# A change to a kernel

A Trainium2 kernel in Tile. Each change is traced through the code before it is run; then its result is given, and at the end why.

## The inputs

From the reference program:

~~~python
D_MODEL = 1024
BATCH = 1
SEQ = 512
DEPTH = 2
CHUNK = 64
Q_BLOCK = 128
N_MEM = 256
N_A_LAYERS = DEPTH // 2
N_B_LAYERS = DEPTH - N_A_LAYERS
EPS = 1e-6
M_HEADS = 4
M_HEAD_DIM = D_MODEL // M_HEADS
M_WIDTH = M_HEADS * M_HEAD_DIM
CONV_W = 4
B_HEADS = 8
QK_NOPE = 128
QK_ROPE = 64
QK_HEAD = QK_NOPE + QK_ROPE
V_HEAD = 128
B_WIDTH = B_HEADS * V_HEAD
Q_LORA = 384
KV_LORA = 256
ROPE_THETA = 10000.0
MEM_HEADS = 4
MEM_HEAD_DIM = 128
MEM_WIDTH = MEM_HEADS * MEM_HEAD_DIM
A_IN = 2 * M_WIDTH + 3 * M_WIDTH + 2 * M_HEADS + 2 * MEM_WIDTH
B_IN = Q_LORA + B_WIDTH + 2 * MEM_WIDTH
A_MIX = M_WIDTH + MEM_WIDTH
B_MIX = B_WIDTH + MEM_WIDTH
kernel_name = "yoco_mlstm_mla_memory_trunk"
~~~

The reference program's inputs, by name, type and shape:

~~~text
x: float32 [1, 512, 1024]
mem: float32 [1, 256, 1024]
positions: int32 [1, 512]
a_norm: float32 [1, 1024]
a_w_in: float32 [1, 1024, 6152]
a_conv_w: float32 [1, 4, 2048]
a_conv_b: float32 [1, 2048]
a_ig_bias: float32 [1, 4]
a_fg_bias: float32 [1, 4]
a_h_norm: float32 [1, 1024]
a_w_out: float32 [1, 1536, 1024]
b_norm: float32 [1, 1024]
b_w_in: float32 [1, 1024, 2432]
b_q_lat_norm: float32 [1, 384]
b_w_q_up: float32 [1, 384, 1536]
b_q_gain: float32 [1, 192]
b_w_out: float32 [1, 1536, 1024]
kv_norm: float32 [1024]
w_kv_a: float32 [1024, 320]
kv_lat_norm: float32 [256]
w_kv_b: float32 [256, 2048]
k_gain: float32 [192]
mem_norm: float32 [1024]
mem_w_kv: float32 [2, 1024, 1024]
mem_q_gain: float32 [2, 128]
mem_k_gain: float32 [2, 128]
~~~

## The kernel

This version passes the check below.

~~~python
from contextlib import ExitStack
import concourse.bass as bass
import concourse.tile as tile
from concourse import mybir
from concourse._compat import with_exitstack
from concourse.masks import make_identity
F32 = mybir.dt.float32
F32R = mybir.dt.float32r
I32 = mybir.dt.int32
BF16 = mybir.dt.bfloat16
AF = mybir.ActivationFunctionType
ALU = mybir.AluOpType
AX = mybir.AxisListType
P = 128
S = 512
NT = 4
D = 1024
KT = 8
NM = 256
EPS = 1e-6
_PV = {}
_n = 0
for _name, _w in (("an", 8), ("bn", 8), ("kvn", 8), ("mn", 8), ("cw", 64), ("cb", 16), ("hn", 8),
                  ("qlg", 3), ("kvlg", 2), ("mqg", 2), ("mkg", 2), ("qgn", 1), ("kgn", 1), ("gb", 1),
                  ("qgr", 64), ("kgr", 64), ("inv", 32)):
    _PV[_name] = _n
    _n += _w
NPV = _n
NS2 = 6
ROUND = 1.5 * 2.0 ** 23
TURN = (5.112087819725275e-08, 3.2437010161333668e-12, -2.4743378162384033e-05, -1.0299422801979132e-09)
TWO_PI = (6.283203125, -1.7881393432617188e-05, 6.357301909411278e-08)
PI = 3.1415925
def weave(main, side, plan=()):
    for i, _ in enumerate(main):
        for _ in range(plan[i] if i < len(plan) else 1):
            next(side, None)
    for _ in side:
        pass
def chain(*gens):
    for g in gens:
        yield from g
def drain(g):
    for _ in g:
        pass
@with_exitstack
def trunk(ctx: ExitStack, tc: tile.TileContext, pv_d, pos_d, x_d, memT_d, wmem_d, wg_d, wa_d, woa_d,
          wkva_d, wql_d, wb_d, wkvb_d, wqup_d, wob_d, out_d):
    nc = tc.nc
    V, A, G, PE = nc.vector, nc.scalar, nc.gpsimd, nc.tensor
    cp = ctx.enter_context(tc.tile_pool(name="cp", bufs=1))
    wp = ctx.enter_context(tc.tile_pool(name="wp", bufs=1))
    sp = ctx.enter_context(tc.tile_pool(name="sp", bufs=1))
    dp = ctx.enter_context(tc.tile_pool(name="dp", bufs=1, space=bass.MemoryType.DRAM))
    pp = ctx.enter_context(tc.tile_pool(name="pp", bufs=1, space=bass.MemoryType.PSUM))
    cnt = [0]
    def nm(s):
        cnt[0] += 1
        return f"{s}_{cnt[0]}"
    def st(shape, tag, bufs=1, dt=F32):
        return sp.tile(shape, dt, tag=tag, bufs=bufs, name=nm(tag))
    def tiny(shape, dt=F32):
        return sp.tile(shape, dt, tag="tiny", bufs=40, name=nm("tiny"))
    def s2(shape=(P, 512)):
        return st(list(shape), "s2", NS2)
    def acc(shape=(P, 512)):
        return pp.tile(list(shape), F32, tag="acc", bufs=4, name=nm("acc"))
    def att(shape=(P, 512)):
        return pp.tile(list(shape), F32, tag="att", bufs=2, name=nm("att"))
    def tps(shape=(P, 512)):
        return pp.tile(list(shape), F32, tag="tp", bufs=2, name=nm("tp"))
    pv = cp.tile([P, NPV], F32, name="pv")
    pos = cp.tile([P, NT], I32, name="pos")
    ident = cp.tile([P, P], F32, name="ident")
    mhalf = cp.tile([P, 16], F32, name="mhalf")
    one = cp.tile([P, 1], F32, name="one")
    make_identity(nc, ident)
    G.memset(mhalf, -0.5)
    G.memset(one, 1.0)
    warm = cp.tile([P, 1], F32, name="warm")
    A.activation(warm, one, AF.Exp)
    wps = tps([P, P])
    for _ in range(20):
        PE.transpose(wps, ident, ident)
    def col(name, i=0):
        o = _PV[name] + i
        return pv[:, o:o + 1]
    def split(hi, lo, src, scale=None, eng=V):
        if scale is None:
            A.activation(hi, src, AF.Copy)
            eng.tensor_tensor(out=lo, in0=src, in1=hi.bitcast(F32), op=ALU.subtract)
        else:
            A.activation(hi, src, AF.Identity, scale=scale)
            V.scalar_tensor_tensor(out=lo, in0=src, scalar=scale, in1=hi.bitcast(F32),
                                   op0=ALU.mult, op1=ALU.subtract)
    on_pool = iter(())
    def load(src, nk, ncol, gain=None, pieces=1, raw=None):
        n = nk * ncol
        if raw is None:
            raw = wp.tile([P, 1024], F32, tag="wr", bufs=2, name=nm("wr"))
            nc.sync.dma_start(raw[:, :n], src)
        hi = wp.tile([P, 1024], F32R, tag="wh", bufs=2, name=nm("wh"))
        lo = wp.tile([P, 1024], F32R, tag="wl", bufs=2, name=nm("wl"))
        r3 = raw[:, :n].rearrange("p (k c) -> p k c", k=nk)
        if gain is not None:
            G.tensor_tensor(out=r3, in0=r3, in1=gain.unsqueeze(2).broadcast_to([P, nk, ncol]), op=ALU.mult)
        for i in range(pieces):
            ps_ = slice(i * n // pieces, (i + 1) * n // pieces)
            split(hi[:, ps_], lo[:, ps_], raw[:, ps_], eng=G if next(on_pool, False) else V)
        return (hi[:, :n].rearrange("p (k c) -> p k c", k=nk), lo[:, :n].rearrange("p (k c) -> p k c", k=nk))
    def prod(items, start, stop):
        left = {}
        for it in items:
            left[id(it[0])] = left.get(id(it[0]), 0) + 1
        seen = set()
        for ps, a_, w_, lhs in items:
            for x in a_:
                PE.matmul(ps, x if lhs else w_[0], w_[0] if lhs else x,
                          start=start and id(ps) not in seen, stop=False)
                seen.add(id(ps))
        for ps, a_, w_, lhs in items:
            left[id(ps)] -= 1
            PE.matmul(ps, a_[0] if lhs else w_[1], w_[1] if lhs else a_[0], start=False,
                      stop=stop and left[id(ps)] == 0)
    def prod_tok(pss, act, w, nk, k0, first, last, done=None):
        n = len(pss)
        step = 1 if last else 2
        for t0 in range(0, n, step):
            prod([(pss[t], act(k0 + k, t), w[k] if isinstance(w, list) else sub(w, slice(None), k), True)
                  for t in range(t0, min(n, t0 + step)) for k in range(nk)], first, last)
            if last and done:
                done(t0, pss[t0])
            if step == 2 or t0 % 2 == 1:
                yield
    def sub(pair, *idx):
        return (pair[0][idx], pair[1][idx])
    def rpow(out, ss, mul, add, n):
        t = tiny([P, n])
        G.tensor_scalar(t, ss, mul, add, op0=ALU.mult, op1=ALU.add)
        G.tensor_tensor(out=out, in0=t, in1=mhalf[:, :n], op=ALU.pow)
    def sqsum(src, accum, scale=1.0):
        j = st([P, 512], "junk", 1, BF16)
        A.activation(j[:, :src.shape[-1]], src, AF.Square, scale=scale, accum_out=accum)
    def proj_T(w, hT, ps):
        for k in range(0, KT, 4):
            prod([(ps, sub(hT, slice(None), j), sub(w, slice(None), j), False) for j in range(k, k + 4)],
                 k == 0, k == 4)
            yield
    def rows(hT, k, t):
        return sub(hT, slice(None), k, slice(t * P, (t + 1) * P))
    def silu2(out, src, t=None):
        t = s2() if t is None else t
        A.activation(t, src, AF.Tanh, scale=0.5)
        V.scalar_tensor_tensor(out=out, in0=t, scalar=1.0, in1=src, op0=ALU.add, op1=ALU.mult)
    rs_mem = cp.tile([P, 2], F32, name="rs_mem")
    gg = cp.tile([P, 3], F32, name="gg")
    def load_memT(stats, between=None):
        his, los, sqs = [], [], []
        for q in range(4):
            raw = st([P, 2, NM], "s2", NS2)
            if q % 2 == 0:
                his.append(st([P, 4, NM], "qk", 4, F32R))
                los.append(st([P, 4, NM], "qk", 4, F32R))
            nc.sync.dma_start(raw, memT_d[:, q * 2:q * 2 + 2])
            if between:
                between(q)
            for k in range(2):
                i = (q % 2) * 2 + k
                split(his[-1][:, i], los[-1][:, i], raw[:, k], col("mn", q * 2 + k))
            if stats:
                sq = st([P, 2, NM], "u4", 5)
                G.tensor_tensor(out=sq, in0=raw, in1=raw, op=ALU.mult)
                if sqs:
                    G.tensor_tensor(out=sq, in0=sq, in1=sqs[-1], op=ALU.add)
                sqs.append(sq)
        def tok(k, t):
            i = (slice(None), k % 4, slice(t * P, (t + 1) * P))
            return his[k // 4][i], los[k // 4][i]
        def norm():
            ps = tps([P, 2])
            for t in range(2):
                for k in range(2):
                    PE.matmul(ps[:, t:t + 1], sqs[-1][:, k, t * P:(t + 1) * P], one, start=k == 0, stop=k == 1)
            ss = tiny([P, 2])
            V.tensor_copy(ss, ps)
            rpow(rs_mem, ss, 1.0 / D, EPS, 2)
        return tok, norm
    def mem_kv(l, mT, mkT, mv, preload=None):
        for half in range(2):
            pss = [acc(), acc()]
            for c in range(4):
                i = half * 4 + c
                raw = preload[i] if preload else None
                w = raw if isinstance(raw, tuple) else load(wmem_d[l, i], 2, 512, raw=raw)
                yield from prod_tok(pss, mT, w, 2, 2 * c, c == 0, c == 3)
            if half == 0:
                ss = tiny([P, 2, 4])
                r = tiny([P, 2, 4])
                mks = []
                for t in range(2):
                    mk = s2()
                    mks.append(mk)
                    A.activation(mk, pss[t], AF.Identity, scale=rs_mem[:, t:t + 1])
                    for h in range(4):
                        sqsum(mk[:, h * P:(h + 1) * P], ss[:, t, h:h + 1])
                rpow(r.rearrange("p a b -> p (a b)"), ss.rearrange("p a b -> p (a b)"), 1.0 / P, EPS, 8)
                for t in range(2):
                    for h in range(4):
                        hs = slice(h * P, (h + 1) * P)
                        G.tensor_scalar(mks[t][:, hs], mks[t][:, hs], r[:, t, h:h + 1], None, op0=ALU.mult)
            else:
                for t in range(2):
                    split(mv[0][:, t], mv[1][:, t], pss[t], rs_mem[:, t:t + 1])
                for t in range(2):
                    tp = tps([P, 4, P])
                    for h in range(4):
                        PE.transpose(tp[:, h], mks[t][:, h * P:(h + 1) * P], ident)
                    ts_ = slice(t * P, (t + 1) * P)
                    split(mkT[0][:, :, ts_], mkT[1][:, :, ts_], tp, gg[:, l:l + 1])
    def mem_proj(groups, w_d, hT, gain, tag, mu, extra=None):
        mq = [(st([P, 2, S], *tag[0], F32R), st([P, 2, S], *tag[1], F32R)) for _ in range(2)]
        sz = [st([P, 2, S], *tag[0]) for _ in range(2)]
        rq = st([P, NT, 4], "rq", 1)
        ss = tiny([P, NT, 4])
        mu.extend((mq, sz, rq))
        qs = [s2() for _ in range(NT)]
        h0 = 0
        for ncol, chunks in groups:
            nh = ncol // P
            pss = [acc() for _ in range(NT)]
            def evac(t, ps, h0=h0, nh=nh):
                q = qs[t][:, h0 * P:(h0 + nh) * P]
                A.activation(q, ps[:, :nh * P], AF.Copy)
                for h in range(nh):
                    sqsum(q[:, h * P:(h + 1) * P], ss[:, t, h0 + h:h0 + h + 1])
                if ps.shape[-1] > nh * P:
                    extra(t, ps[:, nh * P:])
            for src, k0, nk in chunks:
                w = load(src, nk, ncol, None if gain is None else pv[:, _PV[gain] + k0:_PV[gain] + k0 + nk])
                yield from prod_tok([ps[:, :ncol] for ps in pss], lambda k, t: rows(hT, k, t), w, nk, k0,
                                    k0 == 0, k0 + nk == KT, evac)
            h0 += nh
        rpow(rq.rearrange("p a b -> p (a b)"), ss.rearrange("p a b -> p (a b)"), 1.0, P * EPS, 16)
        for c in range(4):
            w = load(w_d[c], KT, P, None if gain is None else pv[:, _PV[gain]:_PV[gain] + KT])
            ps = acc()
            yield from proj_T(w, hT, ps)
            silu2(sz[c // 2][:, c % 2], ps)
            tp = tps([P, 4, P])
            for h in range(4):
                PE.transpose(tp[:, h], qs[c][:, h * P:(h + 1) * P], ident)
            for j in range(2):
                split(mq[j][0][:, :, c * P:(c + 1) * P], mq[j][1][:, :, c * P:(c + 1) * P], tp[:, 2 * j:2 * j + 2])
            yield
    def softmax_rows(rows_, rq):
        n = len(rows_)
        mx = tiny([P, n])
        for j, ps in enumerate(rows_):
            V.tensor_reduce(mx[:, j:j + 1], ps, axis=AX.X, op=ALU.max)
        nb = tiny([P, n])
        V.scalar_tensor_tensor(out=nb, in0=mx, scalar=-1.0, in1=rq, op0=ALU.mult, op1=ALU.mult)
        pr = s2([P, 512])
        out = []
        sm = tiny([P, n])
        o = 0
        for j, ps in enumerate(rows_):
            out.append(pr[:, o:o + ps.shape[-1]])
            o += ps.shape[-1]
            A.activation(out[j], ps, AF.Exp, bias=nb[:, j:j + 1], scale=rq[:, j:j + 1], accum_out=sm[:, j:j + 1])
        V.reciprocal(sm, sm)
        for j in range(n):
            V.tensor_scalar(out[j], out[j], sm[:, j:j + 1], None, op0=ALU.mult)
        return out
    def gate_out(yT, row, ps, sz):
        y = s2()
        V.scalar_tensor_tensor(out=y, in0=ps, scalar=0.5, in1=sz, op0=ALU.mult, op1=ALU.mult)
        split(yT[0][:, row], yT[1][:, row], y)
    def mem_attn(mu, mkT, mv, yT):
        mq, sz, rq = mu
        prs, pTs = {}, {}
        def scores(h):
            prs[h] = []
            for j in range(2):
                ps = att([P, 2, 256])
                for t in range(2):
                    tt = 2 * j + t
                    prod([(ps[:, t], sub(mq[h // 2], slice(None), h % 2, slice(tt * P, (tt + 1) * P)),
                           sub(mkT, slice(None), h), True)], True, True)
                prs[h] += softmax_rows([ps[:, 0], ps[:, 1]], rq[:, 2 * j:2 * j + 2, h])
        def trans(h):
            pT = st([P, 2, S], "s4", 2, F32R), st([P, 2, S], ("gt", "z4")[h % 2], 1, F32R)
            for kt in range(2):
                tp = tps()
                for t in range(NT):
                    PE.transpose(tp[:, t * P:(t + 1) * P], prs[h][t][:, kt * P:(kt + 1) * P], ident)
                split(pT[0][:, kt], pT[1][:, kt], tp)
            pTs[h] = pT
        def values(h):
            ps = att()
            prod([(ps, sub(pTs[h], slice(None), kt), sub(mv, slice(None), kt, slice(h * P, (h + 1) * P)), False)
                  for kt in range(2)], True, True)
            gate_out(yT, 8 + h, ps, sz[h // 2][:, h % 2])
        for i in range(6):
            if 0 <= i - 1 < 4:
                trans(i - 1)
            if i < 4:
                scores(i)
            if 0 <= i - 2 < 4:
                values(i - 2)
            yield
    def load_x(src, eng, space=None, between=None):
        xs = []
        for half in range(2):
            ts = []
            for j in range(2):
                if between:
                    between(half * 2 + j)
                t_ = st([P, 2, 512], "u4", 5) if space is None else space[:, half * 2 + j]
                eng.dma_start(t_, src[j * 256:(j + 1) * 256, half * 512:(half + 1) * 512]
                              .rearrange("(t p) c -> p t c", p=P))
                ts += [t_[:, 0], t_[:, 1]]
            xs.append(ts)
        return xs
    def out_proj(w_d, yT, done):
        for half in range(2):
            pss = [acc() for _ in range(NT)]
            for c in range(6):
                w = load(w_d[half * 6 + c], 2, 512)
                yield from prod_tok(pss, lambda k, t: rows(yT, (8, 9, 10, 11, 0, 1, 2, 3, 4, 5, 6, 7)[k], t), w, 2, 2 * c,
                                    c == 0, c == 5, lambda t, ps: done(half, t, ps))
    A.dma_start(pv, pv_d)
    A.dma_start(pos, pos_d)
    tabs = cp.tile([P, 4, NT, 64], F32, name="tabs")
    def rope_tables():
        posf = tiny([P, NT])
        V.tensor_copy(posf, pos)
        ang = s2([P, NT, 32])
        for t in range(NT):
            V.tensor_scalar(ang[:, t], pv[:, _PV["inv"]:_PV["inv"] + 32], posf[:, t:t + 1], None, op0=ALU.mult)
        a = ang.rearrange("p a b -> p (a b)")
        wk = st([P, 6, P], "s4", 2)
        a0, r, t1, t2, g, a1 = (wk[:, i] for i in range(6))
        def rnd(out, src, mag=1.0):
            V.tensor_scalar(out, src, ROUND * mag, ROUND * mag, op0=ALU.add, op1=ALU.subtract)
        def tt(out, x, y, op):
            V.tensor_tensor(out=out, in0=x, in1=y, op=op)
        def fma(out, x, c, y):
            V.scalar_tensor_tensor(out=out, in0=x, scalar=c, in1=y, op0=ALU.mult, op1=ALU.add)
        rnd(a0, a, 2.0 ** 23)
        tt(t1, a, a0, ALU.subtract)
        rnd(a1, t1, 2.0 ** 14)
        tt(r, t1, a1, ALU.subtract)
        V.tensor_scalar(t1, a0, TURN[0], None, op0=ALU.mult)
        rnd(t2, t1)
        tt(g, t1, t2, ALU.subtract)
        fma(g, a0, TURN[1], g)
        V.tensor_scalar(t1, a1, TURN[2], None, op0=ALU.mult)
        rnd(t2, t1)
        tt(t1, t1, t2, ALU.subtract)
        tt(g, g, t1, ALU.add)
        fma(g, a1, TURN[3], g)
        rnd(t2, g)
        tt(g, g, t2, ALU.subtract)
        def reduce():
            V.tensor_scalar(t1, r, 0.15915494309189535, None, op0=ALU.mult)
            rnd(t1, t1)
            for c in TWO_PI:
                fma(r, t1, -c, r)
        reduce()
        fma(r, g, 6.283185307179586, r)
        reduce()
        V.tensor_scalar(r, r, PI, -PI, op0=ALU.min, op1=ALU.max)
        A.activation(a0, r, AF.Abs)
        V.tensor_scalar(a0, a0, -1.0, 1.5707963267948966, op0=ALU.mult, op1=ALU.add)
        A.activation(wk[:, 2:4], wk[:, 0:2], AF.Sin)
        cs = t1.rearrange("p (a b) -> p a b", a=NT)
        sn = t2.rearrange("p (a b) -> p a b", a=NT)
        for i, gname in enumerate(("qgr", "kgr")):
            o = _PV[gname]
            g1 = pv[:, o:o + 32].unsqueeze(1).broadcast_to([P, NT, 32])
            g2 = pv[:, o + 32:o + 64].unsqueeze(1).broadcast_to([P, NT, 32])
            tt(tabs[:, 2 * i, :, 0:32], cs, g1, ALU.mult)
            tt(tabs[:, 2 * i, :, 32:64], cs, g2, ALU.mult)
            V.tensor_scalar(a1, t2, -1.0, None, op0=ALU.mult)
            tt(tabs[:, 2 * i + 1, :, 0:32], a1.rearrange("p (a b) -> p a b", a=NT), g2, ALU.mult)
            tt(tabs[:, 2 * i + 1, :, 32:64], sn, g1, ALU.mult)
    def new_mkv():
        return ((st([P, 4, NM], "mkT", 1, F32R), st([P, 4, NM], "v", 2, F32R)),
                (st([P, 2, 512], "mv", 1, F32R), st([P, 2, 512], "v", 2, F32R)))
    V.tensor_tensor(out=gg[:, 0:2], in0=pv[:, _PV["mqg"]:_PV["mqg"] + 2],
                    in1=pv[:, _PV["mkg"]:_PV["mkg"] + 2], op=ALU.mult)
    V.tensor_tensor(out=gg[:, 2:3], in0=col("qgn"), in1=col("kgn"), op=ALU.mult)
    wraw = st([P, 6, 1024], "yTh"), st([P, 6, 1024], "yTl")
    pre = [wraw[0][:, i] for i in range(6)] + [wraw[1][:, i] for i in range(2)]
    def early(q):
        if q != 2:
            nc.sync.dma_start(pre[min(q, 2)], wmem_d[0, min(q, 2)])
        if q < 2:
            pre[q] = load(None, 2, 512, pieces=2, raw=pre[q])
    mT, mnorm = load_memT(True, early)
    mkT, mv = new_mkv()
    hT = (st([P, KT, S], "hTh", 1, F32R), st([P, KT, S], "hTl", 1, F32R))
    yT = (st([P, 12, S], "yTh", 1, F32R), st([P, 12, S], "yTl", 1, F32R))
    def x_prep(xs, hT):
        rs = tiny([P, NT])
        sa = tiny([P, 2, NT])
        for half in range(2):
            for t in range(NT):
                if t % 2:
                    j = st([P, 512], "m4", 1, BF16)
                    V.scalar_tensor_tensor(out=j, in0=xs[half][t], scalar=1.0, in1=xs[half][t], op0=ALU.mult,
                                           op1=ALU.mult, accum_out=sa[:, half, t:t + 1])
                else:
                    sqsum(xs[half][t], sa[:, half, t:t + 1])
        V.tensor_tensor(out=sa[:, 0], in0=sa[:, 0], in1=sa[:, 1], op=ALU.add)
        rpow(rs, sa[:, 0], 1.0 / D, EPS, NT)
        for half in range(2):
            for t in range(NT):
                if half and t % 2:
                    A.activation(xs[half][t], xs[half][t], AF.Copy, scale=rs[:, t:t + 1])
                else:
                    V.tensor_scalar(xs[half][t], xs[half][t], rs[:, t:t + 1], None, op0=ALU.mult)
        yield
        for k in range(KT):
            tp = tps()
            for t in range(NT):
                PE.transpose(tp[:, t * P:(t + 1) * P], xs[k // 4][t][:, (k % 4) * P:(k % 4 + 1) * P], ident)
            split(hT[0][:, k], hT[1][:, k], tp, col("an", k))
            if k % 2:
                yield
    def rest(j):
        if j < 3:
            nc.sync.dma_start(pre[3 + j], wmem_d[0, 3 + j])
    xs = load_x(x_d, nc.sync, wraw[1][:, 2:6].rearrange("p a (b c) -> p a b c", b=2), rest)
    for i in range(6, 8):
        nc.sync.dma_start(pre[i], wmem_d[0, i])
    kv0 = mem_kv(0, mT, mkT, mv, pre)
    xp = x_prep(xs, hT)
    for _ in range(3):
        next(kv0)
    mnorm()
    next(xp)
    weave(kv0, xp)
    bcol = cp.tile([P, NT, 4, 4], F32, name="bcol")
    em = cp.tile([P, NT, 4], F32, name="em")
    m4 = st([P, S], "m4")
    gtk = st([P, NT, 36], "s4", 2)
    G.memset(gtk, 0.0)
    def gate_cols(t, ps):
        V.tensor_copy(gtk[:, t, 0:4], ps[:, 0:4])
        V.tensor_copy(gtk[:, t, 32:36], ps[:, 4:8])
    def gates():
        ps = tps([36, S])
        for t in range(NT):
            PE.transpose(ps[:, t * P:(t + 1) * P], gtk[:, t], ident)
        gw = st([36, 2, S], "s4", 2)
        fr = gw[32:36, 0]
        e = gw[32:36, 1]
        A.activation(fr, ps[32:36], AF.Identity, bias=pv[32:36, _PV["gb"]:_PV["gb"] + 1])
        A.activation(e, fr, AF.Abs)
        A.activation(e, e, AF.Exp, scale=-1.0)
        A.activation(e, e, AF.Ln, bias=one[32:36])
        lf = s2([4, S])
        V.scalar_tensor_tensor(out=lf, in0=fr, scalar=0.0, in1=e, op0=ALU.min, op1=ALU.subtract)
        ir = s2([4, S])
        A.activation(ir, ps[0:4], AF.Identity, bias=pv[0:4, _PV["gb"]:_PV["gb"] + 1])
        mask = s2([4, S])
        V.memset(mask, 1.0)
        V.memset(mask.rearrange("p (a b) -> p a b", a=NT)[:, :, 0:1], 0.0)
        b = s2([4, S])
        V.tensor_tensor_scan(b, mask, lf, 0.0, op0=ALU.mult, op1=ALU.add)
        R = s2([P, S])
        V.memset(R, 0.0)
        V.tensor_tensor(out=R[0:4], in0=ir, in1=b, op=ALU.subtract)
        b3 = b.rearrange("p (a b) -> p a b", a=NT)
        T = tiny([4, 3, 4])
        V.tensor_copy(T[:, 0], b3[:, :, P - 1])
        V.tensor_tensor(out=T[:, 1, 0:3], in0=T[:, 0, 0:3], in1=T[:, 0, 1:4], op=ALU.add)
        V.tensor_tensor(out=T[:, 2, 0:2], in0=T[:, 1, 0:2], in1=T[:, 0, 2:4], op=ALU.add)
        V.memset(mask, 0.0)
        V.tensor_copy(mask.rearrange("p (a b) -> p a b", a=NT)[:, 1:4, 0], T[:, 0, 0:3])
        V.tensor_tensor_scan(ir, mask, R[0:4], 0.0, op0=ALU.add, op1=ALU.max)
        R3 = R.rearrange("p (a b) -> p a b", a=NT)
        for k in range(1, 4):
            n = NT - k
            V.tensor_tensor(out=R3[32 * k:32 * k + 4, 0:n], in0=R3[0:4, 0:n],
                            in1=T[:, k - 1, 0:n].unsqueeze(2).broadcast_to([4, n, P]), op=ALU.add)
        for h in range(4):
            G.dma_start(m4[32 * h:32 * h + 1, :], ir[h:h + 1, :])
        V.scalar_tensor_tensor(out=lf, in0=b, scalar=-1.0, in1=ir, op0=ALU.mult, op1=ALU.subtract)
        V.tensor_scalar(lf, lf, 85.0, None, op0=ALU.min)
        tp = tps([P, NT, P])
        for c in range(NT):
            PE.transpose(tp[:, c], R[:, c * P:(c + 1) * P], ident)
        for k in range(4):
            V.tensor_copy(bcol[:, :, k], tp[:, :, 32 * k:32 * k + 4])
        tp = tps([P, NT, 4])
        for c in range(NT):
            PE.transpose(tp[:, c], lf[:, c * P:(c + 1) * P], ident[0:4, 0:4])
        A.activation(em, tp, AF.Exp)
    heads = [{} for _ in range(4)]
    def a_qk(h):
        i0 = 4 + 20 * (h // 2) + 12 * (h % 2)
        r = 4 + 2 * (h % 2)
        for n, name in enumerate("qk"):
            heads[h][name] = st([P, 2, S], "qk", 4, F32R), yT[n][:, r:r + 2]
        for i in range(4):
            w = load(wa_d[i0 + i], KT, P)
            ps = acc()
            yield from proj_T(w, hT, ps)
            j = (8 if i >= 2 else 0) + 2 * h + i % 2
            tmp = st([P, 2, S], "kl")
            raw, u = tmp[:, 0], tmp[:, 1]
            A.activation(raw, ps, AF.Copy)
            V.tensor_scalar(u, raw, col("cw", 48 + j), col("cb", j), op0=ALU.mult, op1=ALU.add)
            for d in range(1, 4):
                V.scalar_tensor_tensor(out=u[:, d:], in0=raw[:, :S - d], scalar=col("cw", (3 - d) * 16 + j),
                                       in1=u[:, d:], op0=ALU.mult, op1=ALU.add)
            silu2(u, u, raw)
            hi, lo = heads[h]["qk"[i // 2]]
            split(hi[:, i % 2], lo[:, i % 2], u)
            yield
    def tok_proj(i0, evac):
        pss = [acc() for _ in range(NT)]
        for c in range(4):
            w = load(wa_d[i0 + c], 2, 512)
            yield from prod_tok(pss, lambda k, t: rows(hT, k, t), w, 2, 2 * c, c == 0, c == 3, evac)
    def a_v(pr):
        vs = []
        for j in range(2):
            v = st([P, NT, 258], "v", 2, F32R), st([P, NT, 256], "u4", 5, F32R)
            G.memset(v[0][:, :, 256:258].bitcast(F32), 1.0)
            heads[2 * pr + j]["v"] = v
            vs.append(v)
        def evac(t, ps):
            for j in range(2):
                split(vs[j][0][:, t, 0:256], vs[j][1][:, t], ps[:, j * 256:(j + 1) * 256])
        yield from tok_proj(8 + 20 * pr, evac)
    def a_oz(h):
        gt = st([P, NT, 256], ("gt", "z4")[h % 2])
        heads[h]["g"] = gt
        def evac(t, ps):
            th = s2()
            A.activation(th, ps, AF.Tanh, scale=0.5)
            V.scalar_tensor_tensor(out=th[:, 256:], in0=th[:, 256:], scalar=1.0, in1=ps[:, 256:],
                                   op0=ALU.add, op1=ALU.mult)
            V.scalar_tensor_tensor(out=gt[:, t], in0=th[:, :256], scalar=1.0, in1=th[:, 256:],
                                   op0=ALU.add, op1=ALU.mult)
        yield from tok_proj(4 + 20 * (h // 2) + (8, 16)[h % 2], evac)
    OFF = (0, 512, 896, 1152)
    def blk(c, i):
        o = OFF[c] + (i - c) * P
        return slice(o, o + P)
    def a_attn(h):
        q, k, v, gt = (heads[h][n] for n in "qkvg")
        mb = s2()
        G.partition_broadcast(mb, m4[32 * h:32 * h + 1, :])
        ph = st([P, 1280], "e", 1, F32R)
        pl = st([P, 896], "u4", 5, F32R), st([P, 384], "u4", 5, F32R)
        def low(c, i):
            o = blk(c, i).start - (0 if c < 2 else 896)
            return pl[c // 2][:, o:o + P]
        for c in range(NT):
            n = (NT - c) * P
            e = s2()
            G.tensor_scalar(e[:, :P], mb[:, c * P:(c + 1) * P], -1.0, bcol[:, c, 0, h:h + 1], op0=ALU.mult, op1=ALU.add)
            G.affine_select(e[:, :P], e[:, :P], pattern=[[1, P]], compare_op=ALU.is_ge, fill=-1.0e5, base=0,
                            channel_multiplier=-1)
            A.activation(e[:, :P], e[:, :P], AF.Exp)
            for i in range(c + 1, NT):
                A.activation(e[:, (i - c) * P:(i - c + 1) * P], mb[:, i * P:(i + 1) * P], AF.Exp,
                             bias=bcol[:, c, i - c, h:h + 1], scale=-1.0)
            ps = att()
            m = max(n, 256)
            pm = ps[:, :m]
            prod([(pm, sub(k, slice(None), d, slice(c * P, (c + 1) * P)), sub(q, slice(None), d, slice(S - m, S)), True)
                  for d in range(2)], True, True)
            V.scalar_tensor_tensor(out=e[:, :n], in0=ps[:, m - n:m], scalar=1.0 / 64.0, in1=e[:, :n], op0=ALU.mult,
                                   op1=ALU.mult)
            o = OFF[c] - (0 if c < 2 else 896)
            split(ph[:, OFF[c]:OFF[c] + n], pl[c // 2][:, o:o + n], e[:, :n])
            if c == 1:
                yield
        yield
        num = st([P, NT, 258], "s4", 2)
        ss = tiny([P, NT])
        for i in range(NT):
            ps = att()
            for c in range(i + 1):
                PE.matmul(ps[:, :258], ph[:, blk(c, i)], v[0][:, c], start=c == 0, stop=False)
                PE.matmul(ps[:, :258], low(c, i), v[0][:, c], start=False, stop=False)
                PE.matmul(ps[:, :256], ph[:, blk(c, i)], v[1][:, c], start=False, stop=c == i)
            A.activation(num[:, i], ps[:, :258], AF.Copy)
            sqsum(num[:, i, 0:256], ss[:, i:i + 1])
            if i == 1:
                yield
        den = tiny([P, NT])
        V.scalar_tensor_tensor(out=den, in0=num[:, :, 256], scalar=-1.0, in1=num[:, :, 256], op0=ALU.mult, op1=ALU.max)
        V.tensor_tensor(out=den, in0=den, in1=em[:, :, h], op=ALU.max)
        V.reciprocal(den, den)
        V.tensor_tensor(out=ss, in0=ss, in1=den, op=ALU.mult)
        V.tensor_tensor(out=ss, in0=ss, in1=den, op=ALU.mult)
        r = tiny([P, NT])
        rpow(r, ss, 1.0 / 256, EPS, NT)
        V.scalar_tensor_tensor(out=r, in0=den, scalar=0.25, in1=r, op0=ALU.mult, op1=ALU.mult)
        for i in range(NT):
            V.scalar_tensor_tensor(out=num[:, i, 0:256], in0=num[:, i, 0:256], scalar=r[:, i:i + 1], in1=gt[:, i],
                                   op0=ALU.mult, op1=ALU.mult)
        yield
        yield
        for d in range(2):
            tp = tps()
            for i in range(NT):
                PE.transpose(tp[:, i * P:(i + 1) * P], num[:, i, d * P:(d + 1) * P], ident)
            row = 2 * h + d
            split(yT[0][:, row], yT[1][:, row], tp, col("hn", row))
        yield
    wqa = [(264, [(wg_d[:, k0 * 264:(k0 + nk) * 264], k0, nk) for k0, nk in ((0, 3), (3, 3), (6, 2))]),
           (256, [(wa_d[c], 4 * c, 4) for c in range(2)])]
    wa_d = wa_d[2:]
    mu = []
    on_pool = iter((False,) * 9 + (True,) * 8)
    drain(mem_proj(wqa, wa_d, hT, None, (("u4", 5), ("qk", 4)), mu, gate_cols))
    gates()
    weave(chain(a_qk(0), a_v(0), a_oz(0)), mem_attn(mu, mkT, mv, yT), (1, 0) * 6)
    weave(chain(a_qk(1), a_oz(1)), a_attn(0))
    rope_tables()
    weave(chain(a_qk(2), a_v(1), a_oz(2)), a_attn(1))
    weave(chain(a_qk(3), a_oz(3)), a_attn(2))
    x1 = []
    x1_d = dp.tile([S, D], F32, name="x1_d")
    ss1 = cp.tile([P, NT, 2], F32, name="ss1")
    def a_done(half, t, ps):
        V.tensor_tensor(out=x1[half][t], in0=ps, in1=x1[half][t], op=ALU.add)
        sqsum(x1[half][t], ss1[:, t, half:half + 1])
        nc.sync.dma_start(x1_d[t * P:(t + 1) * P, half * 512:(half + 1) * 512], x1[half][t])
    op = out_proj(woa_d, yT, a_done)
    at = a_attn(3)
    next(at)
    for i in range(12):
        next(op)
        next(at, None)
        if i == 3:
            x1.extend(load_x(x_d, nc.sync))
    drain(at)
    mT, _ = load_memT(False)
    drain(op)
    mkT, mv = new_mkv()
    kv1 = mem_kv(1, mT, mkT, mv)
    hT = (st([P, KT, S], "hTh", 1, F32R), st([P, KT, S], "hTl", 1, F32R))
    yT = (st([P, 12, S], "yTh", 1, F32R), st([P, 12, S], "yTl", 1, F32R))
    def b_prep():
        for t in range(NT):
            s1 = tiny([P, 1])
            V.tensor_tensor(out=s1, in0=ss1[:, t, 0:1], in1=ss1[:, t, 1:2], op=ALU.add)
            rs = tiny([P, 1])
            rpow(rs, s1, 1.0 / D, EPS, 1)
            for half in range(2):
                xn = s2()
                V.tensor_scalar(xn, x1[half][t], rs, None, op0=ALU.mult)
                tp = tps([P, 4, P])
                for k in range(4):
                    PE.transpose(tp[:, k], xn[:, k * P:(k + 1) * P], ident)
                split(hT[0][:, half * 4:half * 4 + 4, t * P:(t + 1) * P],
                      hT[1][:, half * 4:half * 4 + 4, t * P:(t + 1) * P], tp)
            yield
    weave(kv1, b_prep())
    sspe = cp.tile([P, NT], F32, name="sspe")
    ckT, qlT = [], []
    def new_lat(n):
        ts = [st([P, 2, S], "u4", 5, F32R) for _ in range(n)]
        if n == 2:
            return [[t_[:, k] for k in range(2)] for t_ in ts]
        return [[ts[0][:, 0], ts[0][:, 1], ts[1][:, 0]], [ts[2][:, 0], ts[2][:, 1], ts[1][:, 1]]]
    class Latent:
        def __init__(self, w_d, ncol, gain, n, dstT, gname):
            self.w_d, self.ncol, self.gain, self.n, self.dstT, self.gname = w_d, ncol, gain, n, dstT, gname
        def mm(self):
            self.pss = [acc() for _ in range(NT)]
            for c in range(4):
                w = load(self.w_d[c], 2, self.ncol, pv[:, _PV[self.gain] + 2 * c:_PV[self.gain] + 2 * c + 2])
                yield from prod_tok([ps[:, :self.ncol] for ps in self.pss], lambda k, t: rows(hT, k, t), w, 2, 2 * c,
                                    c == 0, c == 3)
        def evac(self):
            ss = tiny([P, NT])
            if self.ncol == 320:
                e = st([P, NT, 320], "e")
                self.cs = [e[:, t] for t in range(NT)]
            else:
                self.cs = [s2() for _ in range(NT)]
            for t in range(NT):
                c_ = self.cs[t]
                A.activation(c_[:, :self.ncol], self.pss[t][:, :self.ncol], AF.Copy)
                sqsum(c_[:, :self.n], ss[:, t:t + 1])
                if self.ncol > self.n:
                    sqsum(c_[:, self.n:self.ncol], sspe[:, t:t + 1])
            r = tiny([P, NT])
            rpow(r, ss, 1.0 / self.n, EPS, NT)
            for t in range(NT):
                c_ = self.cs[t][:, :self.n]
                V.tensor_scalar(c_, c_, r[:, t:t + 1], None, op0=ALU.mult)
        def trans(self):
            self.dstT.extend(new_lat(self.n // P))
            for k in range(self.n // P):
                tp = tps()
                for t in range(NT):
                    PE.transpose(tp[:, t * P:(t + 1) * P], self.cs[t][:, k * P:(k + 1) * P], ident)
                split(self.dstT[0][k], self.dstT[1][k], tp, col(self.gname, k))
    lk = Latent(wkva_d, 320, "kvn", 256, ckT, "kvlg")
    lq = Latent(wql_d, 384, "bn", 384, qlT, "qlg")
    def rope(out, src, ti, tmp, tab):
        G.tensor_tensor(out=out, in0=src, in1=tab(2 * ti, 0, 64), op=ALU.mult)
        G.tensor_tensor(out=tmp[..., 0:32], in0=src[..., 32:64], in1=tab(2 * ti + 1, 0, 32), op=ALU.mult)
        G.tensor_tensor(out=tmp[..., 32:64], in0=src[..., 0:32], in1=tab(2 * ti + 1, 32, 64), op=ALU.mult)
        G.tensor_tensor(out=out, in0=out, in1=tmp, op=ALU.add)
    kb = st([P, NT, 64], "m4")
    kl = st([P, 2, S], "kl", 1, F32R)
    G.memset(kl[64:128, 0].bitcast(F32), 0.0)
    G.memset(kl[0:64, 1].bitcast(F32), 0.0)
    def latents():
        yield from lk.mm()
        lk.evac()
        for t in range(NT):
            rope(kb[:, t], lk.cs[t][:, 256:320], 1, st([P, 64], "qt", 2), lambda i, a, b, t=t: tabs[:, i, t, a:b])
        m = lq.mm()
        for _ in range(6):
            yield next(m)
        lk.trans()
        yield from m
        lq.evac()
        yield
        lq.trans()
    mu = []
    drain(mem_proj([(512, [(wb_d[c], 2 * c, 2) for c in range(4)])], wb_d[4:8], hT, "bn",
                   (("qk", 4), ("u4", 5)), mu))
    weave(latents(), mem_attn(mu, mkT, mv, yT), (1, 0) * 6)
    pairs = {}
    def lat(c, k, t):
        return c[0][k][:, t * P:(t + 1) * P], c[1][k][:, t * P:(t + 1) * P]
    def b_z(p, c):
        d = pairs.setdefault(p, {})
        if c == 0:
            d["z"] = st([P, 2, S], ("z4", "mv")[p % 2])
        sz = d["z"]
        w = load(wb_d[8 + 2 * p + c], KT, P, pv[:, _PV["bn"]:_PV["bn"] + KT])
        ps = acc()
        yield from proj_T(w, hT, ps)
        silu2(sz[:, c], ps)
        yield
    def b_kv(p):
        d = pairs.setdefault(p, {})
        kns = st([P, NT, 256], "s4", 2)
        krs = s2([P, NT, P])
        d["v"] = vt = st([P, NT, 256], ("gt", "mkT")[p % 2])
        d["ks"] = kns, krs
        w = load(wkvb_d[p], 2, 512)
        for t in range(NT):
            ps = acc()
            prod([(ps, lat(ckT, k, t), sub(w, slice(None), k), True) for k in range(2)], True, True)
            V.tensor_copy(kns[:, t], ps[:, 0:256])
            A.activation(vt[:, t], ps[:, 256:512], AF.Copy)
            ss = tiny([P, 2])
            for h in range(2):
                sqsum(kns[:, t, h * P:(h + 1) * P], ss[:, h:h + 1])
            V.tensor_scalar(ss, ss, sspe[:, t:t + 1], None, op0=ALU.add)
            r2 = tiny([P, 2])
            rpow(r2, ss, 1.0 / 192, EPS, 2)
            for h in range(2):
                hs = slice(h * P, (h + 1) * P)
                V.tensor_scalar(kns[:, t, hs], kns[:, t, hs], r2[:, h:h + 1], None, op0=ALU.mult)
                G.tensor_scalar(krs[:, t, h * 64:(h + 1) * 64], kb[:, t], r2[:, h:h + 1], None, op0=ALU.mult)
            yield
    def b_T(p, name, h):
        d = pairs[p]
        main, rp = d["ks" if name == "k" else "qs"]
        tp = tps()
        if h < 2:
            pair = d.setdefault(name + "n", [])
            pair.append(st([P, 2, S], "qk", 4, F32R))
            for t in range(NT):
                PE.transpose(tp[:, t * P:(t + 1) * P], main[:, t, h * P:(h + 1) * P], ident)
            split(pair[h][:, 0], pair[h][:, 1], tp, gg[:, 2:3] if name == "k" else None)
            return
        d[name + "r"] = r = st([P, 2, S], "v", 2, F32R)
        for t in range(NT):
            PE.transpose(tp[:, t * P:(t + 1) * P], rp[:, t], ident)
        for h in range(2):
            hs, other = slice(h * 64, (h + 1) * 64), slice(64 - h * 64, 128 - h * 64)
            A.activation(r[hs, h], tp[hs], AF.Copy)
            if name == "k":
                V.tensor_copy(r[other, h], tp[hs])
            V.tensor_tensor(out=(kl[hs, h] if name == "k" else r[other, h]), in0=tp[hs], in1=r[hs, h].bitcast(F32),
                            op=ALU.subtract)
    def b_q(p):
        d = pairs[p]
        d["rq"] = rqp = st([P, NT, 2], "rqp", 2)
        w = load(wqup_d[p][:, 0:768], 2, 384), load(wqup_d[p][:, 768:1152], 1, 384)
        qns = st([P, NT, 256], "s4", 2)
        qrs = s2([P, NT, P])
        d["qs"] = qns, qrs
        ssq = tiny([P, NT, 2])
        for t in range(NT):
            ps = acc([P, 384])
            prod([(ps, lat(qlT, k, t), sub(w[k // 2], slice(None), k % 2), True) for k in range(3)], True, True)
            p3 = ps.rearrange("p (a b) -> p a b", a=2)
            V.tensor_copy(qns[:, t].rearrange("p (a b) -> p a b", a=2), p3[:, :, 0:P])
            qx = st([P, 2, 64], "qx", 2)
            A.activation(qx, p3[:, :, P:192], AF.Copy)
            for h in range(2):
                sqsum(p3[:, h], ssq[:, t, h:h + 1])
            rope(qrs[:, t].rearrange("p (a b) -> p a b", a=2), qx, 0, st([P, 2, 64], "qt", 2),
                 lambda i, a, b, t=t: tabs[:, i, t, a:b].unsqueeze(1).broadcast_to([P, 2, b - a]))
            yield
        rpow(rqp.rearrange("p a b -> p (a b)"), ssq.rearrange("p a b -> p (a b)"), 1.0, 192 * EPS, 8)
    def b_attn(p):
        kn, qn, kh, qr, vt, sz, rqp = (pairs[p][n] for n in ("kn", "qn", "kr", "qr", "v", "z", "rq"))
        prs, pTs = {}, {}
        def scores(h, tiles):
            ps = acc() if p < 3 and tiles[0] == 2 else att()
            views = []
            for j, i in enumerate(tiles):
                n = (i + 1) * P
                m = max(n, 256)
                qs = slice(i * P, (i + 1) * P)
                pt = ps[:, j * 256:j * 256 + m]
                prod([(pt, (qn[h][:, 0, qs], qn[h][:, 1, qs]), (kn[h][:, 0, :m], kn[h][:, 1, :m]), True)],
                     True, False)
                PE.matmul(pt, qr[:, h, qs], kh[:, h, :m], start=False, stop=False)
                PE.matmul(pt, qr[:, h, qs], kl[:, h, :m], start=False, stop=True)
                V.memset(pt[0:64, n - 64:n], -1.0e30)
                views.append(pt[:, :n])
            prs[h, tiles] = softmax_rows(views, rqp[:, tiles[0]:tiles[-1] + 1, h])
        def trans(h, tiles):
            if tiles[0] == 0:
                pTs[h] = st([P, 1280], "e", 1)
            tp = tps()
            n = 0
            for i, pr in zip(tiles, prs[h, tiles]):
                for c in range(i + 1):
                    PE.transpose(tp[:, n:n + P], pr[:, c * P:(c + 1) * P], ident)
                    n += P
            o = tiles[0] * (tiles[0] + 1) // 2 * P
            if tiles[0] == 2:
                A.activation(pTs[h][:, o:o + n], tp[:, :n], AF.Copy)
            else:
                V.tensor_copy(pTs[h][:, o:o + n], tp[:, :n])
        def values(h):
            ps = att()
            for i in range(NT):
                for c in range(i + 1):
                    o = (i * (i + 1) // 2 + c) * P
                    PE.matmul(ps[:, i * P:(i + 1) * P], vt[:, c, h * P:(h + 1) * P], pTs[h][:, o:o + P],
                              start=c == 0, stop=c == i)
            gate_out(yT, 2 * p + h, ps, sz[:, h])
        units = [(h, tiles) for h in range(2) for tiles in ((0, 1), (2,), (3,))]
        lag = 2
        for n in range(len(units) + lag + 1):
            if n < len(units):
                scores(*units[n])
            if 0 <= n - lag < len(units):
                trans(*units[n - lag])
            m = n - lag - 1
            if m >= 0 and m % 3 == 2:
                values(m // 3)
            yield
    def b_pair(p):
        yield from b_kv(p)
        yield from b_q(p)
        todo = [(n, h) for h in range(3) for n in "kq"]
        for _ in chain(b_z(p, 0), b_z(p, 1)):
            yield
            b_T(p, *todo.pop(0))
    drain(b_pair(0))
    for p in range(1, 4):
        weave(b_pair(p), b_attn(p - 1), (0,) * 5)
    x1 = load_x(x1_d, nc.sync)
    def b_done(half, t, ps):
        o = s2()
        V.tensor_tensor(out=o, in0=ps, in1=x1[half][t], op=ALU.add)
        A.dma_start(out_d[t * P:(t + 1) * P, half * 512:(half + 1) * 512], o)
    with tc.manual_schedule(engines={mybir.EngineType.PE}):
        weave(out_proj(wob_d, yT, b_done), b_attn(3), (0,1,1,1,1,1,1,1,2))
_OUTS = [((1, S, D), 'float32')]
def _pack(i):
    import numpy as np
    def c(a):
        return np.ascontiguousarray(a)
    def cols(v):
        v = np.asarray(v, dtype=np.float32).reshape(-1, P)
        return v.T
    def chunk(w, k0, nk, c0, nc_):
        b = w[k0 * P:(k0 + nk) * P, c0:c0 + nc_].reshape(nk, P, nc_)
        return b.transpose(1, 0, 2).reshape(P, nk * nc_)
    f = {k: np.asarray(v) for k, v in i.items()}
    gb = np.zeros((P, 1), np.float32)
    gb[0:4, 0] = f["a_ig_bias"][0]
    gb[32:36, 0] = f["a_fg_bias"][0]
    inv = (10000.0 ** (-np.arange(0, 64, 2, dtype=np.float64) / 64)).astype(np.float32)
    qg, kg = f["b_q_gain"][0], f["k_gain"]
    def rep(v):
        return np.broadcast_to(v, (P, v.shape[0]))
    pv = np.concatenate([
        cols(f["a_norm"][0]), cols(f["b_norm"][0]), cols(f["kv_norm"]), cols(f["mem_norm"]),
        cols(f["a_conv_w"][0]), cols(f["a_conv_b"][0]), cols(f["a_h_norm"][0]), cols(f["b_q_lat_norm"][0]),
        cols(f["kv_lat_norm"]), cols(f["mem_q_gain"]), cols(f["mem_k_gain"]), cols(qg[:128]), cols(kg[:128]), gb,
        rep(qg[128:]), rep(kg[128:]), rep(inv)], axis=1)
    assert pv.shape == (P, NPV)
    r = {}
    r["pv"] = c(pv)
    r["pos"] = c(f["positions"][0].reshape(NT, P).T)
    r["x"] = c(f["x"][0])
    r["memT"] = c(f["mem"][0].T.reshape(KT, P, NM).transpose(1, 0, 2))
    r["wmem"] = c(np.stack([np.stack([chunk(f["mem_w_kv"][l], 2 * k, 2, half * 512, 512)
                                      for half in range(2) for k in range(4)]) for l in range(2)]))
    wa = f["a_w_in"][0]
    r["wg"] = c(chunk(np.concatenate([wa[:, 5128:5384], wa[:, 5120:5128]], axis=1), 0, KT, 0, 264))
    ch = [chunk(wa, 4 * k, 4, 5384, 256) for k in range(2)]
    ch += [chunk(wa, 0, KT, 5640 + t * P, P) for t in range(4)]
    def qk(h):
        return [chunk(wa, 0, KT, base + h * 256 + t * P, P) for base in (0, 1024) for t in range(2)]
    def oz(h):
        w = np.concatenate([wa[:, 3072 + h * 256:3328 + h * 256], wa[:, 4096 + h * 256:4352 + h * 256]], axis=1)
        return [chunk(w, 2 * k, 2, 0, 512) for k in range(4)]
    for pr in range(2):
        ch += qk(2 * pr)
        ch += [chunk(wa, 2 * k, 2, 2048 + pr * 512, 512) for k in range(4)]
        ch += oz(2 * pr) + qk(2 * pr + 1) + oz(2 * pr + 1)
    r["wa"] = c(np.stack(ch))
    def wout(w):
        return c(np.stack([chunk(w, (8, 10, 0, 2, 4, 6)[cc], 2, half * 512, 512)
                           for half in range(2) for cc in range(6)]))
    r["woa"] = wout(f["a_w_out"][0])
    r["wkva"] = c(np.stack([chunk(f["w_kv_a"], 2 * k, 2, 0, 320) for k in range(4)]))
    wb = f["b_w_in"][0]
    r["wql"] = c(np.stack([chunk(wb, 2 * k, 2, 0, 384) for k in range(4)]))
    ch = [chunk(wb, 2 * k, 2, 384 + 1024, 512) for k in range(4)]
    for t in range(4):
        ch.append(chunk(wb, 0, KT, 384 + 1024 + 512 + t * P, P))
    for t in range(8):
        ch.append(chunk(wb, 0, KT, 384 + t * P, P))
    r["wb"] = c(np.stack(ch))
    kvb = f["w_kv_b"].reshape(256, 4, 2, 2, P).transpose(0, 1, 3, 2, 4).reshape(256, 2048)
    r["wkvb"] = c(np.stack([chunk(kvb, 0, 2, p * 512, 512) for p in range(4)]))
    r["wqup"] = c(np.stack([chunk(f["b_w_q_up"][0], 0, 3, p * 384, 384) for p in range(4)]))
    r["wob"] = wout(f["b_w_out"][0])
    return r
def kernel(**inputs):
    import numpy as _np
    import concourse.bacc as _bacc
    import concourse.tile as _tile
    from concourse import mybir as _mybir
    from concourse.bass_utils import run_bass_kernel_spmd as _run
    nc = _bacc.Bacc("TRN2", target_bir_lowering=False, num_devices=1)
    packed = _pack(inputs)
    arrays, args = {}, []
    for name in ("pv", "pos", "x", "memT", "wmem", "wg", "wa", "woa", "wkva", "wql", "wb", "wkvb", "wqup",
                 "wob"):
        a = packed[name]
        arrays[f"in_{name}_dram"] = a
        args.append(nc.dram_tensor(f"in_{name}_dram", a.shape, _mybir.dt.from_np(a.dtype), kind="ExternalInput").ap())
    args.append(nc.dram_tensor("out_0_dram", (S, D), _mybir.dt.from_np(_np.dtype("float32")),
                               kind="ExternalOutput").ap())
    with _tile.TileContext(nc, schedule_with_timeline_sim=True) as tc:
        trunk(tc, *args)
    r = _run(nc, [arrays], core_ids=[0])
    return r.results[0]["out_0_dram"].reshape(1, S, D)
~~~

## The check

Each version is built for the chip and then run in the instruction-level simulator with its race detector on. The run must end, and the outputs must be finite and agree with the reference within bounds. A version can fail by a data race, a semaphore race, a deadlock, NaN or inf, wrong values, a read of memory that it has not written, or a refusal by the build. The simulator fills memory that was never written with NaN and refuses most reads of bytes that still belong to an earlier tile. Tile gives a tile its slot at its first write; tiles of one tag take their slots in the order in which the code first writes them, while other ready work may be reordered; a deadlock over slots is found when the kernel is built.

## Change 1, to the kernel above

~~~diff
--- before.py
+++ after.py
@@ -788,7 +788,7 @@
             hs, other = slice(h * 64, (h + 1) * 64), slice(64 - h * 64, 128 - h * 64)
             A.activation(r[hs, h], tp[hs], AF.Copy)
             if name == "k":
-                V.tensor_copy(r[other, h], tp[hs])
+                V.tensor_copy(r[other, h], r[hs, h])
             V.tensor_tensor(out=(kl[hs, h] if name == "k" else r[other, h]), in0=tp[hs], in1=r[hs, h].bitcast(F32),
                             op=ALU.subtract)
     def b_q(p):
@@ -827,8 +827,9 @@
                      True, False)
                 PE.matmul(pt, qr[:, h, qs], kh[:, h, :m], start=False, stop=False)
                 PE.matmul(pt, qr[:, h, qs], kl[:, h, :m], start=False, stop=True)
-                V.memset(pt[0:64, n - 64:n], -1.0e30)
                 views.append(pt[:, :n])
+            for v in views:
+                V.memset(v[0:64, -64:], -1.0e30)
             prs[h, tiles] = softmax_rows(views, rqp[:, tiles[0]:tiles[-1] + 1, h])
         def trans(h, tiles):
             if tiles[0] == 0:
@@ -871,15 +872,15 @@
             yield
             b_T(p, *todo.pop(0))
     drain(b_pair(0))
-    for p in range(1, 4):
-        weave(b_pair(p), b_attn(p - 1), (0,) * 5)
+    weave(b_pair(1), b_attn(0), (0,) * 5)
     x1 = load_x(x1_d, nc.sync)
     def b_done(half, t, ps):
         o = s2()
         V.tensor_tensor(out=o, in0=ps, in1=x1[half][t], op=ALU.add)
         A.dma_start(out_d[t * P:(t + 1) * P, half * 512:(half + 1) * 512], o)
     with tc.manual_schedule(engines={mybir.EngineType.PE}):
-        weave(out_proj(wob_d, yT, b_done), b_attn(3), (0,1,1,1,1,1,1,1,2))
+        weave(chain(*(b_pair(p) for p in range(2, 4)), out_proj(wob_d, yT, b_done)),
+              chain(*(b_attn(p) for p in range(1, 4))), ((0,) * 5 + (1,) * 9) * 2)
 _OUTS = [((1, S, D), 'float32')]
 def _pack(i):
     import numpy as np
~~~

### Trace

1. The diff, in order.
   - `b_T`: the source of the second copy for "k" becomes `r[hs, h]` (SBUF, tag v, F32R) instead of `tp[hs]` (PSUM).
   - `scores`: the -1.0e30 memsets move behind all matmuls of the unit and address `v[0:64, -64:]`.
   - Driver: of the old loop's pairs only `b_pair(1)` stays outside. `x1 = load_x(...)` (tag u4, 4 tiles) now precedes pairs 2 and 3. Pairs 2, 3 and `out_proj` are chained under manual PE order, with attns 1 to 3 as the side and plan `((0,)*5+(1,)*9)*2`.

2. `V.tensor_copy(r[other, h], r[hs, h])`. The source is written one line above by `A.activation(r[hs, h], tp[hs], AF.Copy)`, on the same tile, so Tile orders the pair. For h=0 it reads partitions 0-63 and writes 64-127, disjoint. There is one SBUF input, so the two-input quadrant hazard does not arise. Both sides are 4-byte F32R, and the value is the rounded one already in `r`. The subtraction still reads `tp[hs]` minus the high part. Values hold.

3. Memset. For tiles (0,1), j=0 has n=128, m=256 and its view is columns 0-127; j=1 has n=256 and its view is columns 256-511. `-64:` gives n-64..n, as before, under NumPy-like slicing. Can the later placement lose a mask? Formerly tile 1's `start=True` matmul followed tile 0's memset. Now both groups finish, then both masks, then `softmax_rows` reads. The Trainium skill's PSUM page says a `first_mm` clears bits and not data; group 0 is complete before group 1 starts, so nothing accumulates wrongly. Same-bank accesses of V and PE lie in one tile, which Tile serializes.

4. Plan count. `b_pair`: 4 yields in `b_kv`, 4 in `b_q`, 6 around `b_z`, so 14 = 5+9. `b_attn`: `len(units)+lag+1` = 9 yields. During pair 2 (i=0..13), attn(1) runs n=0..8 at i=5..13. During pair 3 (i=14..27), attn(2) runs at i=19..27; its first `next` also ends attn(1). Pair 3's last `b_T` runs on resumption, before `out_proj`. From i=28 the default is 1: attn(3) n=0..8 at i=28..36. All keys of `pairs[p]` exist at each start.

5. Does `out_proj` read rows 6, 7 too early? Chunks c=0..4 give 2 yields each, i=28..37; c=5 starts after i=37. `values(1)` of attn(3) is at n=8, i=36. Rows 4, 5 (c=4) belong to attn(2), done by i=27. The writes precede the reads.

6. Could fixed PE order deadlock on slots? Tag qk: 4 slots, all held by the previous pair's kn and qn. `b_T(k,0)` follows i=8 with n=3 done, and kn[0] is last read at n=2; `b_T(k,1)` follows n=5, the last read of kn[1]. Tag v: `b_T(k,2)` follows n=7. Tag e has one slot: at n=5 `trans(1,(0,1))` needs it for a V copy while `values(0)` still has to read the old tile. PE only writes tp there and goes on to `values(0)`, which needs no tp, so V's copy is then released. Tag s2, 6 slots: krs, qrs, three `pr`, one temporary; each `pr` is freed by a transpose two units later, earlier in PE order than the first write that needs it. Tag acc: attns 1 and 2 are over before `out_proj` takes four; attn(3) uses att.

7. Tag u4, 5 slots: ckT holds 2, qlT 3. x1's four writes stand in code before pair 2 and 3's reads of ckT and qlT. Is that a cycle? A release depends on all accessors, so x1's first tiles wait for `b_kv(3)` and the others for `b_q(3)`. No u4 tile is first written after x1. Nothing in the pairs or attns reads x1; only `b_done` does, first at c=5. The weight DMAs share the sync engine, but only PE is under manual order, so ready loads can be placed ahead of the waiting x1 loads. The wait ends. It also cannot overwrite ckT early, since the slot comes at first write after release.

8. Other alternating tags: z of pair 3 (mv) follows attn(1), over at i=13; its v (mkT) likewise. gt and z4 of pair 2 follow attn(0), already drained. `wh`/`wl` hold two loads in `b_q`, and `b_kv`'s third is finished by then.

9. Weighing: no certain fault. The riskiest new access is the early x1 load against live u4 latents; it is closed by x1's only reader being `b_done` and by manual order covering only `mybir.EngineType.PE`. How `manual_schedule` treats instructions ahead of its block is not shown, and leaves some risk of a slot deadlock. The forecast is a pass.

Verdict before the run: it passes the check (chance of passing: 72 in 100).

### Result

The version passed the check.

## Why change 1 passed

A near version read memory that it had not written, or went out of bounds:

~~~text
RuntimeError: Attempt to read data for sbuf tensor yTh_626_3857 (id: 500) accessed memory that's potentially conflicting with
  - yTh_26_172 (line 61, id: 39)
~~~

From that version to this one:

~~~diff
--- before.py
+++ after.py
@@ -881,5 +881,5 @@
     with tc.manual_schedule(engines={mybir.EngineType.PE}):
         weave(chain(*(b_pair(p) for p in range(2, 4)), out_proj(wob_d, yT, b_done)),
-              chain(*(b_attn(p) for p in range(1, 4))), ((0,) * 5 + (1,) * 9) * 3)
+              chain(*(b_attn(p) for p in range(1, 4))), ((0,) * 5 + (1,) * 9) * 2)
 _OUTS = [((1, S, D), 'float32')]
 def _pack(i):
~~~

The place most easily broken is the order between `values` of `b_attn(3)`, which writes `yT` rows 6 and 7, and chunk c=5 of `out_proj`, which reads them. The plan `((0,) * 5 + (1,) * 9) * 2` settles it. Pairs 2 and 3 yield 14 times each, i=0 to 27. Past the plan's 28 entries `weave` uses 1, so `b_attn(3)` runs n=0 to 8 at i=28 to 36. `gate_out` writes row 6 at n=5 (i=33) and row 7 at n=8 (i=36). Chunks c=0 to 4 use i=28 to 37; c=5 is traced after that.

With `* 3`, five more zeros hold `b_attn(3)` back to i=33 to 41, so row 6 comes at i=38 and row 7 at i=41. But the first part of c=5 is traced before the side's turn at i=38. That read therefore precedes the write of its rows. The message names `yTh_626_3857`, conflicting with `yTh_26_172`; counting `nm` calls gives `yTh_26` as layer A's `yT`. The row is not named; row 6 is likely. The rule comes from the code's trace order and the check's refusal of a read of an earlier tile's bytes.

On a chip. No chip run of this version is shown, and a pass in the simulator leaves that open.

The trace in hindsight. The forecast was right. Step 5 decided it: "c=5 starts after i=37" against `values(1)` at i=36 recounts correctly, a margin of one turn. Step 4's 14 yields per pair and 9 per attention also recount. Step 9 named the early `x1` load as the riskiest access, whereas the near version failed at the order closed in step 5. The result settles the doubt about `manual_schedule` and the slot waits of `x1`: the build found no deadlock. The step 6 tally for s2 ("three `pr`, one temporary") was an estimate, since `silu2` and `gate_out` also take s2 slots; the pass settles it only for this build.

To carry over. When a weave plan is lengthened or shortened, count both generators' yields and check that each row's write is traced before the consumer's first read of it, including what the default of 1 does past the plan's end.
